# A change to a kernel

A Trainium2 kernel in Tile. Each change is traced through the code before it is run; then its result is given, and at the end why.

## The inputs

From the reference program:

~~~python
D_MODEL = 1024
BATCH = 1
SEQ = 1024
DEPTH = 1
FOX_HEADS = 8
FOX_HEAD_DIM = 64
FOX_WIDTH = FOX_HEADS * FOX_HEAD_DIM
DIFF_HEADS = 4
DIFF_QK_DIM = 64
DIFF_V_DIM = 2 * DIFF_QK_DIM
DIFF_WIDTH = DIFF_HEADS * DIFF_V_DIM
BRANCH_WIDTH = 512
N_BRANCHES = 2
BLOCK_Q = 128
ROPE_THETA = 10000.0
NORM_EPS = 1e-6
SUBLN_EPS = 1e-5
SPLIT_SIZES = [
    FOX_WIDTH,
    FOX_WIDTH,
    FOX_WIDTH,
    FOX_HEADS,
    FOX_WIDTH,
    DIFF_HEADS * 2 * DIFF_QK_DIM,
    DIFF_HEADS * 2 * DIFF_QK_DIM,
    DIFF_WIDTH,
    DIFF_WIDTH,
    N_BRANCHES * D_MODEL,
]
N_IN = sum(SPLIT_SIZES)
SPLIT_POINTS = [int(v) for v in np.cumsum(SPLIT_SIZES)[:-1]]
kernel_name = "hybrid_fox_diffattn_gated_merge"
_drawn_inputs = setup_inputs
def setup_inputs(seed: int = 0) -> dict:
    key = jax.random.key(seed)
    ks = jax.random.split(key, 13)
    f32 = jnp.float32
    x = jax.random.normal(ks[0], (BATCH, SEQ, D_MODEL), f32)
    g_pre = 1.0 + 0.1 * jax.random.normal(ks[1], (DEPTH, D_MODEL), f32)
    w_in = jax.random.normal(ks[2], (DEPTH, D_MODEL, N_IN), f32) * D_MODEL ** -0.5
    b_forget = jax.random.uniform(ks[3], (DEPTH, FOX_HEADS), f32, minval=1.0, maxval=5.0)
    lambda_q1 = 0.1 * jax.random.normal(ks[4], (DEPTH, DIFF_QK_DIM), f32)
    lambda_k1 = 0.1 * jax.random.normal(ks[5], (DEPTH, DIFF_QK_DIM), f32)
    lambda_q2 = 0.1 * jax.random.normal(ks[6], (DEPTH, DIFF_QK_DIM), f32)
    lambda_k2 = 0.1 * jax.random.normal(ks[7], (DEPTH, DIFF_QK_DIM), f32)
    g_subln = 1.0 + 0.1 * jax.random.normal(ks[8], (DEPTH, DIFF_V_DIM), f32)
    w_branch = jax.random.normal(ks[9], (DEPTH, N_BRANCHES, BRANCH_WIDTH, D_MODEL), f32) * BRANCH_WIDTH ** -0.5
    w_out = jax.random.normal(ks[10], (DEPTH, D_MODEL, D_MODEL), f32) * D_MODEL ** -0.5
    g_post = 1.0 + 0.1 * jax.random.normal(ks[11], (DEPTH, D_MODEL), f32)
    return {"x": x, "g_pre": g_pre, "w_in": w_in, "b_forget": b_forget,
            "lambda_q1": lambda_q1, "lambda_k1": lambda_k1,
            "lambda_q2": lambda_q2, "lambda_k2": lambda_k2,
            "g_subln": g_subln, "w_branch": w_branch, "w_out": w_out,
            "g_post": g_post}
def setup_inputs(seed=0):
    import zlib
    import numpy as np
    out = dict(_drawn_inputs(seed))
    spreads = {}
    factors = {'lambda_k1': 2.696, 'lambda_q2': 2.86}
    for name, (base, spread) in spreads.items():
        noise = np.random.default_rng([zlib.crc32(name.encode()), seed]).standard_normal(out[name].shape)
        drawn = base * np.exp(spread * noise) if base else spread * noise
        out[name] = __import__('jax').numpy.asarray(drawn.astype(out[name].dtype))
    for name, factor in factors.items():
        out[name] = (out[name] * factor).astype(out[name].dtype)
    return out
~~~

## The kernel

This version passes the check below. Parts that the changes do not touch are left out, as marked.

~~~python
import math
from contextlib import ExitStack
import concourse.bass as bass
import concourse.tile as tile
from concourse import mybir
from concourse.masks import make_identity
from concourse._compat import with_exitstack
F32 = mybir.dt.float32
F32R = mybir.dt.float32r
BF16 = mybir.dt.bfloat16
AF = mybir.ActivationFunctionType
ALU = mybir.AluOpType
PSUM = bass.MemoryType.PSUM
DRAM = bass.MemoryType.DRAM
P = 128
S = 1024
D = 1024
KT = D // P
NB = S // P
CH = 512
NEG = -1.0e30
SKEW = 1
YORD = ((), (0,), (1,), (2,), (3,), (4, 5), (6, 7), ())
ZFILL = ((0,), (1,), (2,), (3,), (4,), (), (5,), (6, 7))
BIG = 3.0e38
EPS = 1e-6
SUB_EPS = 1e-5
LAM_INIT = 0.8 - 0.6 * math.exp(-0.3 * 0)
QA, KA_, VA, ZA, QB, KB_, VB, ZB, GT = 0, 512, 1024, 1544, 2056, 2568, 3080, 3592, 4104
def f32(ap):
    return ap.bitcast(F32)
# ... lines 32 to 50 left out
):
    nc = tc.nc
    x2 = x[0]
    w = w_in[0]
    wb = w_branch[0]
    wo = w_out[0]
    out2 = out[0]
    const = ctx.enter_context(tc.tile_pool(name="const", bufs=1))
    small = ctx.enter_context(tc.tile_pool(name="small", bufs=4))
    dram = ctx.enter_context(tc.tile_pool(name="dram", bufs=1, space=DRAM))
    hpool = ctx.enter_context(tc.tile_pool(name="hpool", bufs=1))
    wpool = ctx.enter_context(tc.tile_pool(name="wpool", bufs=2))
    ident = const.tile([P, P], F32, name="ident")
    make_identity(nc, ident)
    identb = const.tile([P, P], BF16, name="identb")
    nc.vector.tensor_copy(identb, ident)
    maskb = const.tile([P, P], BF16, name="maskb")
# ... lines 68 to 72 left out
    mhalf = const.tile([P, 1], F32, name="mhalf")
    nc.gpsimd.memset(mhalf, -0.5)
    bf_bc = const.tile([P, 8], F32, name="bf_bc")
    gsub = const.tile([P, 1], F32, name="gsub")
    nlam = const.tile([P, 1], F32, name="nlam")
    fg = const.tile([P, NB, 8], F32, name="fg")
    hT = [[[hpool.tile([P, 4, CH], F32R, tag=f"h{part}{kh}{sh}", name=f"hT{part}{kh}{sh}")
            for sh in range(2)] for kh in range(2)] for part in range(2)]
    vb_d = dram.tile([S, 4, 256], F32, name="vb_d")
    va_d = dram.tile([S, 4, 256], F32, name="va_d")
    cum_d = dram.tile([8, S], F32, name="cum_d")
    y_d = [dram.tile([P, S], F32, name=f"y_d{t}") for t in range(8)]
    g_d = [[dram.tile([P, S], F32, name=f"g_d{d}_{b}") for b in range(2)] for d in range(KT)]
    z_d = [dram.tile([P, S], F32, name=f"z_d{t}") for t in range(8)]
    def rstd_of(dst, ss, n, eps):
        nc.gpsimd.tensor_scalar(dst, ss, 1.0 / n, eps, op0=ALU.mult, op1=ALU.add)
        nc.gpsimd.tensor_tensor(dst, dst, mhalf, op=ALU.pow)
    bigs = ExitStack()
    big = bigs.enter_context(tc.tile_pool(name="big", bufs=3))
    with ExitStack() as st:
        vw = st.enter_context(tc.tile_pool(name="vw", bufs=1))
        xp = st.enter_context(tc.tile_pool(name="xp", bufs=2))
        tps = st.enter_context(tc.tile_pool(name="tps", bufs=2, space=PSUM))
        pv1 = st.enter_context(tc.tile_pool(name="pv1", bufs=2, space=PSUM))
        g_row = vw.tile([1, D], F32, name="g_row")
        nc.sync.dma_start(g_row, g_pre[0:1])
        one1 = vw.tile([1, P], F32, name="one1")
        nc.gpsimd.memset(one1, 1.0)
        g_bc = vw.tile([P, D], F32, name="g_bc")
        for half in range(2):
            hs = slice(half * CH, (half + 1) * CH)
            tp = tps.tile([P, CH], F32, tag="tp", name=f"gbc{half}")
# ... lines 105 to 108 left out
        def load_wv(k):
            raw = xp.tile([P, 1032], F32, tag="wvraw", name=f"wvraw{k}", bufs=3)
            nc.sync.dma_start(raw[:, 0:512], w[k * P:(k + 1) * P, VB:VB + 512])
            nc.sync.dma_start(raw[:, 512:1032], w[k * P:(k + 1) * P, VA:VA + 520])
            wv_hi[k] = vw.tile([P, 1032], F32R, name=f"wvhi{k}")
            wv_lo[k] = vw.tile([P, 1032], F32R, name=f"wvlo{k}")
            for a, b in ((0, 512), (512, 1032)):
                nc.gpsimd.tensor_scalar(
                    wv_hi[k][:, a:b], raw[:, a:b], 1.0, 1.0, op0=ALU.mult, op1=ALU.mult)
                nc.vector.tensor_tensor(
                    wv_lo[k][:, a:b], raw[:, a:b], wv_hi[k][:, a:b], op=ALU.subtract)
        def x_block(i):
            xs = wpool.tile([P, D], F32, tag="wraw", name=f"xs{i}")
            nc.sync.dma_start(xs, x2[i * P:(i + 1) * P, :])
            xg = xp.tile([P, D], F32, tag="xg", name=f"xg{i}", bufs=2)
            ss = small.tile([P, 1], F32, tag="ss", name=f"ss{i}")
            nc.scalar.activation(xg, xs, AF.Square, accum_out=ss)
            rs = small.tile([P, 1], F32, tag="rs", name=f"rs{i}")
            rstd_of(rs, ss, D, EPS)
            for half in range(2):
# ... lines 129 to 131 left out
                tp = tps.tile([P, CH], F32, tag="tp", name=f"xt{i}_{half}")
# ... lines 133 to 140 left out
        def v_block(i):
# ... lines 142 to 144 left out
            ps = [
                pv1.tile([P, CH], F32, tag=f"v{n}", name=f"pv{i}_{n}")[:, 0:b - a]
# ... lines 147 to 156 left out
            sb = wpool.tile([P, 4, 256], F32R, tag="whi", name=f"vbs{i}")
# ... lines 158 to 161 left out
            sa = wpool.tile([P, 8, 128], F32R, tag="wlo", name=f"vas{i}")
# ... lines 163 to 179 left out
    def load_w(name, src, hi_act=False, lo_pool=False):
        raw = wpool.tile([P, KT, P], F32, tag="wraw", name=f"raw_{name}")
        nc.sync.dma_start(raw, src)
        hi = wpool.tile([P, KT, P], F32R, tag="whi", name=f"hi_{name}")
        lo = wpool.tile([P, KT, P], F32R, tag="wlo", name=f"lo_{name}")
        if hi_act:
            nc.scalar.copy(hi, raw)
        else:
            nc.gpsimd.tensor_scalar(hi, raw, 1.0, 1.0, op0=ALU.mult, op1=ALU.mult)
        eng = nc.gpsimd if lo_pool else nc.vector
        eng.tensor_tensor(lo, raw, hi, op=ALU.subtract)
        return hi, lo
    def w_cols(c0):
        return w[:, c0:c0 + P].rearrange("(k p) n -> p k n", p=P)
    def project(ps, wt, c):
        hi, lo = wt
        for k in range(KT):
            for a, h in ((hi, 0), (hi, 1), (lo, 0)):
                nc.tensor.matmul(
                    ps, lhsT=a[:, k, :], rhs=hT[h][k // 4][c][:, k % 4, :],
                    start=(k == 0 and a is hi and h == 0), stop=(k == KT - 1 and a is lo))
    with ExitStack() as st:
        qk = st.enter_context(tc.tile_pool(name="qk", bufs=2))
        pp = st.enter_context(tc.tile_pool(name="pp", bufs=6))
        ptp = st.enter_context(tc.tile_pool(name="ptp", bufs=3))
        stg = st.enter_context(tc.tile_pool(name="stg", bufs=2))
        pj = st.enter_context(tc.tile_pool(name="pj", bufs=2, space=PSUM))
        sps = st.enter_context(tc.tile_pool(name="sps", bufs=3, space=PSUM))
        tps = st.enter_context(tc.tile_pool(name="tps2", bufs=2, space=PSUM))
        yps = st.enter_context(tc.tile_pool(name="yps", bufs=1, space=PSUM))
        nc.sync.dma_start(gsub, g_subln.rearrange("o p -> p o"))
        nc.gpsimd.tensor_scalar(gsub, gsub, 1.0 - LAM_INIT, 1.0, op0=ALU.mult, op1=ALU.mult)
        cosT = big.tile([P, S], F32, tag="big", name="cosT")
        nc.sync.dma_start(cosT, cos_t)
        sinT = big.tile([P, S], F32, tag="big", name="sinT")
        nc.sync.dma_start(sinT, sin_t)
        dmask = big.tile([P, S], F32, tag="big", name="dmask")
# ... lines 217 to 221 left out
        def unit_proj(u):
# ... lines 223 to 225 left out
            T = {}
            for n in ("TA", "TB", "KA", "KB", "KC"):
                T[n] = qk.tile([P, S], F32R, tag=n, name=f"{n}{u}")
            def rope(ps, c, nm):
                sl = slice(c * CH, (c + 1) * CH)
                raw = stg.tile([P, CH], F32, tag="raw", name=f"raw{nm}", bufs=3)
                nc.scalar.copy(raw, ps)
                sw = stg.tile([P, CH], F32, tag="sw", name=f"sw{nm}")
                for b in range(4):
                    o = b ^ 1
                    nc.sync.dma_start(sw[b * 32:(b + 1) * 32, :], raw[o * 32:(o + 1) * 32, :])
                nc.vector.tensor_tensor(raw, raw, cosT[:, sl], op=ALU.mult)
                nc.gpsimd.tensor_tensor(sw, sw, sinT[:, sl], op=ALU.mult)
                nc.vector.tensor_tensor(raw, raw, sw, op=ALU.add)
                return raw
            def q_chunk(wt, c):
                sl = slice(c * CH, (c + 1) * CH)
                ps = pj.tile([P, CH], F32, tag="pj", name=f"pq{u}_{c}")
                project(ps, wt, c)
                src = rope(ps, c, f"q{u}_{c}") if diff else ps
                TA, TB = T["TA"], T["TB"]
                nc.scalar.copy(TA[0:64, sl], src[0:64])
                nc.vector.tensor_tensor(TA[64:128, sl], src[0:64], TA[0:64, sl], op=ALU.subtract)
                nc.scalar.copy(TB[64:128, sl], src[64:128])
                nc.vector.tensor_tensor(TB[0:64, sl], src[64:128], TB[64:128, sl], op=ALU.subtract)
            def k_chunk(wt, c):
                sl = slice(c * CH, (c + 1) * CH)
                ps = pj.tile([P, CH], F32, tag="pj", name=f"pk{u}_{c}")
                project(ps, wt, c)
                src = rope(ps, c, f"k{u}_{c}") if diff else ps
                A, B, C = T["KA"], T["KB"], T["KC"]
                nc.scalar.copy(A[0:64, sl], src[0:64])
                nc.scalar.copy(B[64:128, sl], src[64:128])
                nc.vector.tensor_tensor(C[0:64, sl], src[0:64], A[0:64, sl], op=ALU.subtract)
                nc.vector.tensor_tensor(C[64:128, sl], src[64:128], B[64:128, sl], op=ALU.subtract)
                nc.sync.dma_start(f32(A[64:128, sl]), f32(A[0:64, sl]))
                nc.sync.dma_start(f32(B[0:64, sl]), f32(B[64:128, sl]))
            box = {}
            def mk(kind, c, c0):
                def run():
                    if kind not in box:
                        box[kind] = load_w(f"{kind}{u}", w_cols(c0))
                    (q_chunk if kind == "q" else k_chunk)(box[kind], c)
                return run
# ... lines 270 to 272 left out
        def z_tasks(t):
            return spill_tasks(f"z{t}", (ZA + t * P) if t < 4 else (ZB + (t - 4) * P), z_d[t])
        def spill_tasks(nm, c0, dst):
            box = {}
            def mk(c):
                def run():
                    if not box:
                        box[0] = load_w(nm, w_cols(c0))
                    ps = pj.tile([P, CH], F32, tag="pj", name=f"p{nm}_{c}")
                    project(ps, box[0], c)
                    zs = stg.tile([P, CH], F32, tag="raw", name=f"s{nm}_{c}", bufs=3)
                    nc.scalar.copy(zs, ps)
                    nc.sync.dma_start(dst[:, c * CH:(c + 1) * CH], zs)
                return run
            return [mk(0), mk(1)]
        def pieces(i):
            n = (i + 1) * P
            if n <= CH:
                return [(0, n)]
            if n == 5 * P:
                return [(0, 3 * P), (3 * P, n)]
            return [(0, CH), (CH, n)]
        def s_row(T, m, i, bias, boff, pe_mask, nm):
            A, B = (T["TA"], T["KA"]) if m == 0 else (T["TB"], T["KB"])
            rows = slice(0, 64) if m == 0 else slice(64, 128)
            C = T["KC"]
            n = (i + 1) * P
            qs = slice(i * P, (i + 1) * P)
            pr = pp.tile([P, S], F32, tag="P", name=f"P{nm}_{m}_{i}")
            mx = small.tile([P, 2], F32, tag="mx", name=f"mx{nm}_{m}_{i}", bufs=8)
            pcs = pieces(i)
            for j, (a, b) in enumerate(pcs):
                ps = sps.tile([P, CH], F32, tag="S", name=f"S{nm}_{m}_{i}_{j}")[:, 0:b - a]
# ... lines 306 to 316 left out
            le = small.tile([P, 1], F32, tag="l", name=f"l{nm}_{m}_{i}", bufs=8)
# ... lines 318 to 321 left out
        def av(rows, g, vt, hoff, fox, evac, nm):
            yp = yps.tile([P, 2 * P], F32, tag="y", name=f"yp{nm}")
            parts = {}
            def trans(jj):
                pt = tps.tile([P, CH], F32, tag="tp", name=f"pt{nm}_{jj}")
                ph = ptp.tile([P, CH], F32R, tag="ph", name=f"ph{nm}_{jj}")
                pl = ptp.tile([P, CH], F32R, tag="pl", name=f"pl{nm}_{jj}")
# ... lines 329 to 364 left out
        def unit_attn(u, T):
            diff = u < 4
            t = u if diff else u - 4
            vt = qk.tile([P, NB, 256], F32R, tag="V", name=f"V{u}")
# ... lines 369 to 371 left out
            def load():
                nc.sync.dma_start(f32(vt), src)
                if not diff:
                    for m in range(2):
                        b = big.tile([P, S], F32, tag="big", name=f"cb{u}_{m}")
                        h = 2 * t + m
                        nc.sync.dma_start(b, cum_d[h:h + 1, :].to_broadcast([P, S]))
                        cb.append(b)
            if diff:
                def row(i, rows):
                    boff = S - (i + 1) * P
                    p1, l1 = s_row(T, 0, i, dmask, boff, False, f"d{u}")
                    p2, l2 = s_row(T, 1, i, dmask, boff, False, f"d{u}")
                    n = (i + 1) * P
                    nc.vector.tensor_tensor(l2, l2, nlam, op=ALU.mult)
                    nc.gpsimd.tensor_scalar(
                        p2[:, 0:n], p2[:, 0:n], l2, 1.0, op0=ALU.mult, op1=ALU.mult)
                    nc.vector.scalar_tensor_tensor(
                        p1[:, 0:n], p1[:, 0:n], l1, p2[:, 0:n], op0=ALU.mult, op1=ALU.add)
                    rows[i] = p1
                def evac(g):
                    def run(yp):
                        ys = stg.tile([P, 2 * P], F32, tag="ys", name=f"ys{u}_{g}")
                        nc.scalar.copy(ys, yp)
                        nc.sync.dma_start(y_d[u][:, g * 2 * P:(g + 1) * 2 * P], ys)
                    return run
# ... lines 398 to 403 left out
            else:
                ysb = {}
                def row(m, i, rows):
                    p1, l1 = s_row(T, m, i, cb[m], 0, True, f"f{u}")
                    n = (i + 1) * P
                    nc.gpsimd.tensor_scalar(
                        p1[:, 0:n], p1[:, 0:n], l1, 1.0, op0=ALU.mult, op1=ALU.mult)
                    rows[i] = p1
                def evac(m, g):
                    def run(yp):
                        if m == 0:
                            ysb[g] = stg.tile([P, 2 * P], F32, tag="ys", name=f"ys{u}_{g}")
                        tmp = stg.tile([P, 2 * P], F32, tag="yt", name=f"yt{u}_{m}_{g}", bufs=1)
                        nc.scalar.copy(tmp[64:128], yp[64:128])
                        nc.vector.tensor_tensor(
                            ysb[g][64 * m:64 * m + 64], yp[0:64], tmp[64:128], op=ALU.add)
                        if m == 1:
                            nc.sync.dma_start(y_d[u][:, g * 2 * P:(g + 1) * 2 * P], ysb[g])
                    return run
# ... lines 423 to 431 left out
        lt = pp.tile([P, 4, 64], F32, tag="P", name="lt")
        for n, v in enumerate((lq1, lk1, lq2, lk2)):
            nc.sync.dma_start(lt[:, n, :], v[0:1].to_broadcast([P, 64]))
        le = small.tile([P, 2], F32, tag="le", name="le", bufs=1)
# ... lines 436 to 443 left out
        def forget_sums():
            fgf = fg.rearrange("p a b -> p (a b)")
            fs = pp.tile([P, 4, 64], F32, tag="P", name="fs")
# ... lines 447 to 459 left out
            lf = pp.tile([8, S], F32, tag="P", name="lf")
            cum = pp.tile([8, S], F32, tag="P", name="cum")
            ones8 = pp.tile([8, S], F32, tag="P", name="ones8")
            nc.gpsimd.memset(ones8, 1.0)
            for half in range(2):
                tp = tps.tile([P, CH], F32, tag="tp", name=f"ft{half}")
# ... lines 466 to 472 left out
        T, tasks = unit_proj(0)
# ... lines 474 to 502 left out
    wx = gw.enter_context(tc.tile_pool(name="wx", bufs=2))
    tmp = gw.enter_context(tc.tile_pool(name="tmp", bufs=8))
    ydp = gw.enter_context(tc.tile_pool(name="ydp", bufs=1))
    xst = ExitStack()
    xps = xst.enter_context(tc.tile_pool(name="xps", bufs=8, space=PSUM))
    onesr = wx.tile([P, P], F32R, tag="onesr", name="onesr", bufs=1)
    nc.gpsimd.tensor_scalar(onesr, ident, 0.0, 1.0, op0=ALU.mult, op1=ALU.add)
    epsb = wx.tile([P, 1], F32, tag="epsb", name="epsb", bufs=1)
    nc.gpsimd.memset(epsb, SUB_EPS)
    def split(dst, src, hi_eng=None):
        hi, lo = dst[:, 0], dst[:, 1]
        nc.scalar.copy(hi, src)
        nc.vector.tensor_tensor(lo, src, hi, op=ALU.subtract)
    opn = [0]
    def a_operands(nm, a11, a12, a21, a22, kt, order):
        res = {}
        s = {}
        def comb(name, x, y, op):
            t = wx.tile([P, kt, P], F32, tag="comb", name=f"{name}_{nm}", bufs=3)
            (nc.gpsimd if kt == 4 else nc.vector).tensor_tensor(t, x, y, op=op)
            return t
        def src(m):
            if m in (5, 6, 3) and "1" not in s:
                s["1"] = comb("S1", a21, a22, ALU.add)
            if m in (6, 3) and "2" not in s:
                s["2"] = comb("S2", s["1"], a11, ALU.subtract)
            if m == 3:
                return comb("S4", a12, s["2"], ALU.subtract)
            if m == 7:
                return comb("S3", a11, a21, ALU.subtract)
            return {1: a11, 2: a12, 4: a22, 5: s.get("1"), 6: s.get("2")}[m]
        for m in order:
            v = src(m)
            pool, tag = ((wpool, "whi"), (wpool, "wlo"), (wx, "wop"))[opn[0] % 3]
            opn[0] += 1
            t = pool.tile([P, 2, kt, P], F32R, tag=tag, name=f"a{m}_{nm}")
            split(t, v)
            res[m] = t
        return res
    def wino(nm, a_ops, b_ops, kt, order, out11, out12, out21, out22):
        x, c = {}, {}
        def new(key):
            c[key] = tmp.tile([P, CH], F32, tag="t", name=f"c{key}_{nm}")
            return c[key]
        def add(dst, a, b):
            nc.vector.tensor_tensor(dst, a, b, op=ALU.add)
        for m in order:
            x[m] = xps.tile([P, CH], F32, tag="x", name=f"x{m}_{nm}")
            a = a_ops[m]
            bh, bl = b_ops[m]
            for k in range(kt):
                for n, (ai, bb) in enumerate(((0, bh), (0, bl), (1, bh))):
                    nc.tensor.matmul(x[m], lhsT=a[:, ai, k, :], rhs=bb[:, k, :],
                                     start=(k == 0 and n == 0), stop=(k == kt - 1 and n == 2))
            if m == 1:
                nc.scalar.copy(new("11"), x[1])
            if "u2" not in c and "11" in c and 6 in x:
                add(new("u2"), x[6], c["11"])
            if "12" not in c and "u2" in c and 5 in x:
                add(new("12"), x[5], c["u2"])
            if "u3" not in c and "12" in c and 7 in x:
                c["u3"] = c["u2"]
                add(c["u3"], x[7], c["u3"])
                add(new("22"), x[5], c["u3"])
                out22(c["22"])
            if 2 in x and "u2" in c and out11:
                add(c["11"], x[2], c["11"])
                out11(c["11"])
                out11 = None
            if 3 in x and "12" in c and out12:
                add(c["12"], x[3], c["12"])
                out12(c["12"])
                out12 = None
            if 4 in x and "22" in c and out21:
                add(c["u3"], x[4], c["u3"])
                out21(c["u3"])
                out21 = None
        assert not (out11 or out12 or out21)
    tst = ExitStack()
    tpool = tst.enter_context(tc.tile_pool(name="tpool", bufs=1))
    yz = {}
    def y_load(t):
        g = t // 2
        if t % 2 == 0:
            if t < 4:
                yz[g] = ydp.tile([P, 2, S], F32, tag=f"yd{g}", name=f"yd{g}")
            else:
                yz[g] = hpool.tile([P, 2, S], F32, tag=f"h{g - 2}01", name=f"yf{g}")
        nc.sync.dma_start(yz[g][:, t % 2, :], y_d[t])
    def y_work(t, c):
        ys = yz[t // 2][:, t % 2, c * CH:(c + 1) * CH]
        zs = tmp.tile([P, CH], F32, tag="t", name=f"zs{t}_{c}")
        nc.sync.dma_start(zs, z_d[(t + 4) % 8][:, c * CH:(c + 1) * CH])
        if t < 4:
            sq = tmp.tile([P, CH], F32, tag="t", name=f"sq{t}_{c}")
            nc.scalar.activation(sq, ys, AF.Square)
            sr = wx.tile([P, 2, CH], F32R, tag="wop", name=f"sr{t}_{c}")
            split(sr, sq)
            ps = xps.tile([P, CH], F32, tag="x", name=f"ssq{t}_{c}")
            for part in range(2):
                nc.tensor.matmul(ps, lhsT=onesr, rhs=sr[:, part], start=(part == 0), stop=(part == 1))
            nc.scalar.activation(sq, ps, AF.Sqrt, bias=epsb, scale=1.0 / P)
            nc.vector.reciprocal(sq, sq)
            nc.vector.scalar_tensor_tensor(ys, ys, gsub, sq, op0=ALU.mult, op1=ALU.mult)
        nc.gpsimd.tensor_tensor(ys, ys, zs, op=ALU.mult)
        nc.scalar.activation(zs, zs, AF.Sigmoid)
        nc.vector.tensor_tensor(ys, ys, zs, op=ALU.mult)
    def gate_out(d, br, c, g, src):
        nc.scalar.activation(g, src, AF.Sigmoid)
        nc.sync.dma_start(g_d[d][br][:, c * CH:(c + 1) * CH], g)
    def gates_plain(d):
        for br in range(2):
            wt = load_w(f"g{br}_{d}", w_cols(GT + br * D + d * P), True, True)
            for c in range(2):
                ps = xps.tile([P, CH], F32, tag="x", name=f"pg{d}_{br}_{c}")
                project(ps, wt, c)
                gate_out(d, br, c, tmp.tile([P, CH], F32, tag="t", name=f"g{d}_{br}_{c}"), ps)
    hB = {1: (0, 0), 2: (1, 0), 3: (1, 1)}
    b_ops = {m: (hT[0][kh][sh], hT[1][kh][sh]) for m, (kh, sh) in hB.items()}
    def h_combinations():
        for m in (5, 6, 7, 4):
            b_ops[m] = tuple(
                tpool.tile([P, 4, CH], F32R, tag=f"T{m}{part}", name=f"T{m}{part}")
                for part in range(2))
        for k in range(4):
            def full(kh, sh):
                t = tmp.tile([P, CH], F32, tag="t", name=f"f{kh}{sh}_{k}")
                nc.gpsimd.tensor_tensor(t, hT[0][kh][sh][:, k, :], hT[1][kh][sh][:, k, :], op=ALU.add)
                return t
            def parts(m, t):
                hi, lo = (b_ops[m][part][:, k, :] for part in range(2))
                nc.scalar.copy(hi, t)
                nc.vector.tensor_tensor(lo, t, hi, op=ALU.subtract)
            f12, f11, f22, f21 = full(0, 1), full(0, 0), full(1, 1), full(1, 0)
            nc.vector.tensor_tensor(f11, f12, f11, op=ALU.subtract)
            parts(5, f11)
            nc.vector.tensor_tensor(f11, f22, f11, op=ALU.subtract)
            parts(6, f11)
            nc.vector.tensor_tensor(f12, f22, f12, op=ALU.subtract)
            parts(7, f12)
            nc.vector.tensor_tensor(f21, f21, f11, op=ALU.subtract)
            parts(4, f21)
    def gates_pair(d, order):
        raw = []
        for br in range(2):
            r = wpool.tile([P, KT, P], F32, tag="wraw", name=f"raw{d}_{br}")
            nc.sync.dma_start(r, w_cols(GT + br * D + d * P))
            raw.append(r)
        a = a_operands(f"g{d}", raw[0][:, 0:4], raw[0][:, 4:8], raw[1][:, 0:4], raw[1][:, 4:8], 4, order)
        wino(f"g{d}", a, b_ops, 4, order,
             *(lambda t, br=br, c=c: gate_out(d, br, c, t, t) for br in range(2) for c in range(2)))
    ORD = (1, 6, 5, 7, 2, 3, 4)
# ... lines 655 to 658 left out
    for d in range(1, KT):
# ... lines 660 to 663 left out
        for t in YORD[d]:
            for c in range(2):
                y_work(t, c)
    tst.close()
    mpool = gw.enter_context(tc.tile_pool(name="mpool", bufs=1))
    mg = mpool.tile([P, KT, S], F32, name="mg")
    eslots = [(mpool, f"e{n}") for n in range(4)]
    hslots = [(hpool, f"h{part}{kh}{sh}") for kh, sh in ((0, 0), (1, 0), (1, 1)) for part in range(2)]
    def y_combinations(br, slots):
        lo, hi = (yz[2], yz[3]) if br == 0 else (yz[0], yz[1])
        b11, b12, b21, b22 = lo[:, :, 0:CH], lo[:, :, CH:S], hi[:, :, 0:CH], hi[:, :, CH:S]
        res = {}
        def parts(m, src):
            pool, tag = slots.pop(0)
            t = pool.tile([P, 2, 2, CH], F32R, tag=tag, name=f"y{m}_{br}")
            split(t, src)
            res[m] = (t[:, 0], t[:, 1])
        parts(1, b11)
        t1 = wx.tile([P, 2, CH], F32, tag="tt", name=f"t1_{br}", bufs=1)
        nc.vector.tensor_tensor(t1, b12, b11, op=ALU.subtract)
        parts(5, t1)
        nc.vector.tensor_tensor(t1, b22, t1, op=ALU.subtract)
        parts(6, t1)
        nc.vector.tensor_tensor(t1, b21, t1, op=ALU.subtract)
        parts(4, t1)
        t3 = wx.tile([P, 2, CH], F32, tag="tt", name=f"t3_{br}", bufs=1)
        nc.vector.tensor_tensor(t3, b22, b12, op=ALU.subtract)
        parts(7, t3)
        parts(2, b21)
        parts(3, b22)
        return res
    def branch_pair(br, p, yb):
        raw = wpool.tile([P, 2, 4, P], F32, tag="wraw", name=f"rawb{br}_{p}")
        for n in range(2):
            d = 2 * p + n
            nc.sync.dma_start(
                raw[:, n], wb[br][:, d * P:(d + 1) * P].rearrange("(k p) n -> p k n", p=P))
        a = a_operands(f"b{br}_{p}", raw[:, 0, 0:2], raw[:, 0, 2:4], raw[:, 1, 0:2], raw[:, 1, 2:4], 2, ORD)
        def out(n, c):
            d = 2 * p + n
            m = mg[:, d, c * CH:(c + 1) * CH]
            def run(t):
                if br == 1:
                    nc.sync.dma_start(m, g_d[d][1][:, c * CH:(c + 1) * CH])
                    nc.gpsimd.tensor_tensor(m, t, m, op=ALU.mult)
                else:
                    g = tmp.tile([P, CH], F32, tag="t", name=f"ga{d}_{c}")
                    nc.sync.dma_start(g, g_d[d][0][:, c * CH:(c + 1) * CH])
                    nc.gpsimd.tensor_tensor(g, t, g, op=ALU.mult)
                    (nc.vector if n == c else nc.gpsimd).tensor_tensor(m, m, g, op=ALU.add)
            return run
        wino(f"b{br}_{p}", a, yb, 2, ORD, out(0, 0), out(0, 1), out(1, 0), out(1, 1))
    ybr = y_combinations(1, eslots + hslots[0:3])
    for p in range(4):
        branch_pair(1, p, ybr)
    yar = y_combinations(0, hslots[3:6] + eslots)
    for p in range(4):
        branch_pair(0, p, yar)
    xst.close()
    with ExitStack() as st:
        ops = st.enter_context(tc.tile_pool(name="ops", bufs=8, space=PSUM))
        gp_bc = wx.tile([P, D], F32, tag="tt", name="gp_bc", bufs=1)
        nc.sync.dma_start(gp_bc, g_post[0:1].to_broadcast([P, D]))
        wslots = [(ydp, "yd0"), (ydp, "yd1"), hslots[0], hslots[1], hslots[2], (hpool, "h001"), (hpool, "h101"), hslots[3]]
        wo_t = {}
        for q in range(4):
            for part in range(2):
                pool, tag = wslots[2 * q + part]
                wo_t[part, q] = pool.tile([P, 2, D], F32R, tag=tag, name=f"wo{part}_{q}")
            for k in (2 * q, 2 * q + 1):
                raw = wpool.tile([P, D], F32, tag="wraw", name=f"wor{k}")
                nc.sync.dma_start(raw, wo[k * P:(k + 1) * P, :])
                hi, lo = wo_t[0, q][:, k % 2], wo_t[1, q][:, k % 2]
                nc.gpsimd.tensor_scalar(hi, raw, 1.0, 1.0, op0=ALU.mult, op1=ALU.mult)
                nc.vector.tensor_tensor(lo, raw, hi, op=ALU.subtract)
        def m_parts(i):
            res = []
            src = mg[:, :, i * P:(i + 1) * P]
            hi = wpool.tile([P, KT, P], F32R, tag="whi", name=f"mh{i}")
            lo = wpool.tile([P, KT, P], F32R, tag="wlo", name=f"ml{i}")
            nc.scalar.copy(hi, src)
            nc.vector.tensor_tensor(lo, src, hi, op=ALU.subtract)
            return hi, lo
        def finish(i, ps):
            sl = slice(i * P, (i + 1) * P)
            ss = small.tile([P, 2], F32, tag="oss", name=f"oss{i}")
            xs, o = [], []
            for e in range(2):
                es = slice(e * CH, (e + 1) * CH)
                xs.append(tmp.tile([P, CH], F32, tag="t", name=f"ox{i}_{e}"))
                nc.sync.dma_start(xs[e], x2[sl, es])
                o.append(tmp.tile([P, CH], F32, tag="t", name=f"oo{i}_{e}"))
                nc.scalar.activation(o[e], ps[e], AF.Square, accum_out=ss[:, e:e + 1])
            rs = small.tile([P, 1], F32, tag="ors", name=f"ors{i}")
            nc.vector.tensor_tensor(rs, ss[:, 0:1], ss[:, 1:2], op=ALU.add)
            rstd_of(rs, rs, D, EPS)
            for e in range(2):
                es = slice(e * CH, (e + 1) * CH)
                nc.vector.scalar_tensor_tensor(
                    o[e], ps[e], rs, gp_bc[:, es], op0=ALU.mult, op1=ALU.mult)
                eng = nc.vector if i == NB - 1 and e == 1 else nc.gpsimd
                eng.tensor_tensor(o[e], o[e], xs[e], op=ALU.add)
                nc.sync.dma_start(out2[sl, es], o[e])
        for grp in ((0, 1), (2, 3), (4, 5), (6,), (7,)):
            ps, mp = {}, {}
            for i in grp:
                mp[i] = m_parts(i)
                for e in range(2):
                    ps[i, e] = ops.tile([P, CH], F32, tag="o", name=f"po{i}_{e}")
            order = [(k, e) for k in range(KT) for e in range(2)]
            if len(grp) == 1:
                order.sort(key=lambda ke: ke[1])
            for k, e in order:
                for i in grp:
                    for a, b in ((0, 0), (0, 1), (1, 0)):
                        nc.tensor.matmul(
                            ps[i, e], lhsT=mp[i][a][:, k, :],
                            rhs=wo_t[b, k // 2][:, k % 2, e * CH:(e + 1) * CH],
                            start=(k == 0 and a == 0 and b == 0), stop=(k == KT - 1 and a == 1))
            for i in grp:
                finish(i, [ps[i, 0], ps[i, 1]])
    gw.close()
_INS = ["x", "g_pre", "w_in", "b_forget", "lambda_q1", "lambda_k1", "lambda_q2", "lambda_k2",
        "g_subln", "w_branch", "w_out", "g_post"]
_OUTS = [((1, 1024, 1024), "float32")]
def _rope_tables():
    import numpy as np
    pos = np.arange(S, dtype=np.float32)
    inv = (10000.0 ** (-np.arange(0, 64, 2, dtype=np.float32) / np.float32(64)).astype(np.float64)).astype(np.float32)
    ang = (pos[:, None] * inv[None, :]).astype(np.float64)
    c = np.cos(ang).astype(np.float32).T
    s = np.sin(ang).astype(np.float32).T
    return np.ascontiguousarray(np.concatenate([c, c, c, c])), np.ascontiguousarray(np.concatenate([-s, s, -s, s]))
def kernel(**inputs):
# ... lines 798 to 804 left out
    for name in _INS:
        a = _np.ascontiguousarray(inputs[name])
        arrays[f"in_{name}_dram"] = a
        args.append(nc.dram_tensor(f"in_{name}_dram", a.shape, _mybir.dt.from_np(a.dtype), kind="ExternalInput").ap())
    for name, a in zip(("cos", "sin"), _rope_tables()):
        arrays[f"in_{name}_dram"] = a
        args.append(nc.dram_tensor(f"in_{name}_dram", a.shape, _mybir.dt.from_np(a.dtype), kind="ExternalInput").ap())
    for i, (shape, dtype) in enumerate(_OUTS):
        dt = _mybir.dt.from_np(_np.dtype(dtype))
        args.append(nc.dram_tensor(f"out_{i}_dram", shape, dt, kind="ExternalOutput").ap())
# ... lines 815 to 819 left out
~~~

## The check

Each version is built for the chip and then run in the instruction-level simulator with its race detector on. The run must end, and the outputs must be finite and agree with the reference within bounds. A version can fail by a data race, a semaphore race, a deadlock, NaN or inf, wrong values, a read of memory that it has not written, or a refusal by the build. The simulator fills memory that was never written with NaN and refuses most reads of bytes that still belong to an earlier tile. Tile gives a tile its slot at its first write; tiles of one tag take their slots in the order in which the code first writes them, while other ready work may be reordered; a deadlock over slots is found when the kernel is built.

## Change 1, to the kernel above

~~~diff
--- before.py
+++ after.py
@@ -20,7 +20,8 @@
 CH = 512
 NEG = -1.0e30
 SKEW = 1
-YORD = ((), (0,), (1,), (2,), (3,), (4, 5), (6, 7), ())
+YORD = ((), ((0, 0),), ((0, 1), (1, 0)), ((1, 1), (2, 0)), ((2, 1), (4, 0), (4, 1)),
+        ((3, 0), (5, 0), (5, 1)), ((3, 1), (6, 0), (6, 1), (7, 0), (7, 1)), ())
 ZFILL = ((0,), (1,), (2,), (3,), (4,), (), (5,), (6, 7))
 BIG = 3.0e38
 EPS = 1e-6
@@ -509,37 +510,33 @@
     nc.gpsimd.tensor_scalar(onesr, ident, 0.0, 1.0, op0=ALU.mult, op1=ALU.add)
     epsb = wx.tile([P, 1], F32, tag="epsb", name="epsb", bufs=1)
     nc.gpsimd.memset(epsb, SUB_EPS)
-    def split(dst, src, hi_eng=None):
+    def split(dst, src, eng=nc.vector):
         hi, lo = dst[:, 0], dst[:, 1]
         nc.scalar.copy(hi, src)
-        nc.vector.tensor_tensor(lo, src, hi, op=ALU.subtract)
+        eng.tensor_tensor(lo, src, hi, op=ALU.subtract)
     opn = [0]
-    def a_operands(nm, a11, a12, a21, a22, kt, order):
-        res = {}
-        s = {}
-        def comb(name, x, y, op):
-            t = wx.tile([P, kt, P], F32, tag="comb", name=f"{name}_{nm}", bufs=3)
-            (nc.gpsimd if kt == 4 else nc.vector).tensor_tensor(t, x, y, op=op)
-            return t
-        def src(m):
-            if m in (5, 6, 3) and "1" not in s:
-                s["1"] = comb("S1", a21, a22, ALU.add)
-            if m in (6, 3) and "2" not in s:
-                s["2"] = comb("S2", s["1"], a11, ALU.subtract)
-            if m == 3:
-                return comb("S4", a12, s["2"], ALU.subtract)
-            if m == 7:
-                return comb("S3", a11, a21, ALU.subtract)
-            return {1: a11, 2: a12, 4: a22, 5: s.get("1"), 6: s.get("2")}[m]
-        for m in order:
-            v = src(m)
+    def left_operands(nm, a11, a12, a21, a22):
+        comb = {}
+        def combine(name, x, y, op):
+            if name not in comb:
+                comb[name] = wx.tile([P, 4, P], F32, tag="comb", name=f"{name}_{nm}")
+                nc.gpsimd.tensor_tensor(comb[name], x, y, op=op)
+            return comb[name]
+        def s1():
+            return combine("S1", a21, a22, ALU.add)
+        def s2():
+            return combine("S2", s1(), a11, ALU.subtract)
+        def get(m):
+            v = {1: lambda: a11, 2: lambda: a12, 4: lambda: a22, 5: s1, 6: s2,
+                 3: lambda: combine("S4", a12, s2(), ALU.subtract),
+                 7: lambda: combine("S3", a11, a21, ALU.subtract)}[m]()
             pool, tag = ((wpool, "whi"), (wpool, "wlo"), (wx, "wop"))[opn[0] % 3]
             opn[0] += 1
-            t = pool.tile([P, 2, kt, P], F32R, tag=tag, name=f"a{m}_{nm}")
-            split(t, v)
-            res[m] = t
-        return res
-    def wino(nm, a_ops, b_ops, kt, order, out11, out12, out21, out22):
+            t = pool.tile([P, 2, 4, P], F32R, tag=tag, name=f"a{m}_{nm}")
+            split(t, v, nc.gpsimd if m in (2, 4) else nc.vector)
+            return t
+        return get
+    def wino(nm, left, right, order, out11, out12, out21, out22):
         x, c = {}, {}
         def new(key):
             c[key] = tmp.tile([P, CH], F32, tag="t", name=f"c{key}_{nm}")
@@ -547,13 +544,12 @@
         def add(dst, a, b):
             nc.vector.tensor_tensor(dst, a, b, op=ALU.add)
         for m in order:
+            a = left(m)
             x[m] = xps.tile([P, CH], F32, tag="x", name=f"x{m}_{nm}")
-            a = a_ops[m]
-            bh, bl = b_ops[m]
-            for k in range(kt):
-                for n, (ai, bb) in enumerate(((0, bh), (0, bl), (1, bh))):
-                    nc.tensor.matmul(x[m], lhsT=a[:, ai, k, :], rhs=bb[:, k, :],
-                                     start=(k == 0 and n == 0), stop=(k == kt - 1 and n == 2))
+            for k in range(4):
+                for n, (ai, bi) in enumerate(((0, 0), (0, 1), (1, 0))):
+                    nc.tensor.matmul(x[m], lhsT=a[:, ai, k, :], rhs=right[m][bi][k],
+                                     start=(k == 0 and n == 0), stop=(k == 3 and n == 2))
             if m == 1:
                 nc.scalar.copy(new("11"), x[1])
             if "u2" not in c and "11" in c and 6 in x:
@@ -577,7 +573,11 @@
                 add(c["u3"], x[4], c["u3"])
                 out21(c["u3"])
                 out21 = None
+            yield
         assert not (out11 or out12 or out21)
+    def run_all(*gens):
+        for _ in zip(*gens):
+            pass
     tst = ExitStack()
     tpool = tst.enter_context(tc.tile_pool(name="tpool", bufs=1))
     yz = {}
@@ -618,19 +618,20 @@
                 project(ps, wt, c)
                 gate_out(d, br, c, tmp.tile([P, CH], F32, tag="t", name=f"g{d}_{br}_{c}"), ps)
     hB = {1: (0, 0), 2: (1, 0), 3: (1, 1)}
-    b_ops = {m: (hT[0][kh][sh], hT[1][kh][sh]) for m, (kh, sh) in hB.items()}
+    h_ops = {m: [[hT[part][kh][sh][:, k, :] for k in range(4)] for part in range(2)]
+             for m, (kh, sh) in hB.items()}
     def h_combinations():
         for m in (5, 6, 7, 4):
-            b_ops[m] = tuple(
-                tpool.tile([P, 4, CH], F32R, tag=f"T{m}{part}", name=f"T{m}{part}")
-                for part in range(2))
+            ts = [tpool.tile([P, 4, CH], F32R, tag=f"T{m}{part}", name=f"T{m}{part}")
+                  for part in range(2)]
+            h_ops[m] = [[t[:, k, :] for k in range(4)] for t in ts]
         for k in range(4):
             def full(kh, sh):
                 t = tmp.tile([P, CH], F32, tag="t", name=f"f{kh}{sh}_{k}")
                 nc.gpsimd.tensor_tensor(t, hT[0][kh][sh][:, k, :], hT[1][kh][sh][:, k, :], op=ALU.add)
                 return t
             def parts(m, t):
-                hi, lo = (b_ops[m][part][:, k, :] for part in range(2))
+                hi, lo = h_ops[m][0][k], h_ops[m][1][k]
                 nc.scalar.copy(hi, t)
                 nc.vector.tensor_tensor(lo, t, hi, op=ALU.subtract)
             f12, f11, f22, f21 = full(0, 1), full(0, 0), full(1, 1), full(1, 0)
@@ -648,9 +649,10 @@
             r = wpool.tile([P, KT, P], F32, tag="wraw", name=f"raw{d}_{br}")
             nc.sync.dma_start(r, w_cols(GT + br * D + d * P))
             raw.append(r)
-        a = a_operands(f"g{d}", raw[0][:, 0:4], raw[0][:, 4:8], raw[1][:, 0:4], raw[1][:, 4:8], 4, order)
-        wino(f"g{d}", a, b_ops, 4, order,
-             *(lambda t, br=br, c=c: gate_out(d, br, c, t, t) for br in range(2) for c in range(2)))
+        left = left_operands(f"g{d}", raw[0][:, 0:4], raw[0][:, 4:8], raw[1][:, 0:4], raw[1][:, 4:8])
+        run_all(wino(f"g{d}", left, h_ops, order,
+                     *(lambda t, br=br, c=c: gate_out(d, br, c, t, t)
+                       for br in range(2) for c in range(2))))
     ORD = (1, 6, 5, 7, 2, 3, 4)
     h_combinations()
     gates_plain(0)
@@ -661,127 +663,124 @@
             for t in range(4, 8):
                 y_load(t)
         gates_pair(d, ORD if d < KT - 1 else (7, 5, 6, 4, 1, 2, 3))
-        for t in YORD[d]:
-            for c in range(2):
-                y_work(t, c)
+        for t, c in YORD[d]:
+            y_work(t, c)
     tst.close()
     mpool = gw.enter_context(tc.tile_pool(name="mpool", bufs=1))
     mg = mpool.tile([P, KT, S], F32, name="mg")
-    eslots = [(mpool, f"e{n}") for n in range(4)]
-    hslots = [(hpool, f"h{part}{kh}{sh}") for kh, sh in ((0, 0), (1, 0), (1, 1)) for part in range(2)]
-    def y_combinations(br, slots):
-        lo, hi = (yz[2], yz[3]) if br == 0 else (yz[0], yz[1])
-        b11, b12, b21, b22 = lo[:, :, 0:CH], lo[:, :, CH:S], hi[:, :, 0:CH], hi[:, :, CH:S]
-        res = {}
-        def parts(m, src):
-            pool, tag = slots.pop(0)
-            t = pool.tile([P, 2, 2, CH], F32R, tag=tag, name=f"y{m}_{br}")
-            split(t, src)
-            res[m] = (t[:, 0], t[:, 1])
-        parts(1, b11)
-        t1 = wx.tile([P, 2, CH], F32, tag="tt", name=f"t1_{br}", bufs=1)
-        nc.vector.tensor_tensor(t1, b12, b11, op=ALU.subtract)
-        parts(5, t1)
-        nc.vector.tensor_tensor(t1, b22, t1, op=ALU.subtract)
-        parts(6, t1)
-        nc.vector.tensor_tensor(t1, b21, t1, op=ALU.subtract)
-        parts(4, t1)
-        t3 = wx.tile([P, 2, CH], F32, tag="tt", name=f"t3_{br}", bufs=1)
-        nc.vector.tensor_tensor(t3, b22, b12, op=ALU.subtract)
-        parts(7, t3)
-        parts(2, b21)
-        parts(3, b22)
-        return res
-    def branch_pair(br, p, yb):
-        raw = wpool.tile([P, 2, 4, P], F32, tag="wraw", name=f"rawb{br}_{p}")
-        for n in range(2):
-            d = 2 * p + n
-            nc.sync.dma_start(
-                raw[:, n], wb[br][:, d * P:(d + 1) * P].rearrange("(k p) n -> p k n", p=P))
-        a = a_operands(f"b{br}_{p}", raw[:, 0, 0:2], raw[:, 0, 2:4], raw[:, 1, 0:2], raw[:, 1, 2:4], 2, ORD)
-        def out(n, c):
-            d = 2 * p + n
-            m = mg[:, d, c * CH:(c + 1) * CH]
+    hslot = {(kh, sh): [(hpool, f"h{part}{kh}{sh}") for part in range(2)]
+             for kh in range(2) for sh in range(2)}
+    eslot = [(mpool, f"e{n}") for n in range(4)]
+    def slot(s, shape, dtype, name):
+        return s[0].tile(shape, dtype, tag=s[1], name=name)
+    yT = {}
+    for g, ss in ((2, eslot[0:2]), (3, eslot[2:4]), (0, hslot[0, 0]), (1, hslot[1, 0])):
+        yT[g] = [slot(ss[part], [P, 2, S], F32R, f"yT{part}_{g}") for part in range(2)]
+        for j in range(2):
+            nc.scalar.copy(yT[g][0][:, j], yz[g][:, j])
+            nc.vector.tensor_tensor(yT[g][1][:, j], yz[g][:, j], yT[g][0][:, j], op=ALU.subtract)
+    def branch(d, br, wt, c):
+        ps = xps.tile([P, CH], F32, tag="x", name=f"pb{d}_{br}_{c}")
+        sl = slice(c * CH, (c + 1) * CH)
+        hi, lo = wt
+        for k in range(4):
+            g = k // 2 + (2 if br == 0 else 0)
+            kk = br * 4 + k
+            for a, h in ((hi, 0), (hi, 1), (lo, 0)):
+                nc.tensor.matmul(
+                    ps, lhsT=a[:, kk, :], rhs=yT[g][h][:, k % 2, sl],
+                    start=(k == 0 and a is hi and h == 0), stop=(k == 3 and a is lo))
+        return ps
+    def merge(d, br, c, ps):
+        sl = slice(c * CH, (c + 1) * CH)
+        m = mg[:, d, sl]
+        if br == 0:
+            nc.sync.dma_start(m, g_d[d][0][:, sl])
+            nc.vector.tensor_tensor(m, ps, m, op=ALU.mult)
+        else:
+            g = tmp.tile([P, CH], F32, tag="t", name=f"gb{d}_{c}")
+            nc.sync.dma_start(g, g_d[d][1][:, sl])
+            nc.vector.tensor_tensor(g, ps, g, op=ALU.mult)
+            nc.gpsimd.tensor_tensor(m, m, g, op=ALU.add)
+    for d in range(KT):
+        wbr = load_w(f"br{d}", wb[:, :, d * P:(d + 1) * P].rearrange("a (k p) n -> p (a k) n", p=P), True, True)
+        for br in range(2):
+            for c in range(2):
+                merge(d, br, c, branch(d, br, wbr, c))
+    r_slots = {(1, 1): (ydp, "yd0"), (1, 2): (ydp, "yd1"), (2, 2): hslot[0, 1][0], (2, 1): hslot[0, 1][1]}
+    r = {}
+    for kh, eh in r_slots:
+        r[kh, eh] = slot(r_slots[kh, eh], [P, 4, CH], F32, f"wo{kh}{eh}")
+        nc.sync.dma_start(
+            r[kh, eh],
+            wo[(kh - 1) * CH:kh * CH, (eh - 1) * CH:eh * CH].rearrange("(k p) e -> p k e", p=P))
+    wo_ops = {}
+    def wo_parts(m, src, slots):
+        ts = [slot(ss, [P, 4, CH], F32R, f"wo_op{m}{part}") for part, ss in enumerate(slots)]
+        for j in range(2):
+            js = slice(2 * j, 2 * j + 2)
+            nc.scalar.copy(ts[0][:, js], src[:, js])
+            nc.vector.tensor_tensor(ts[1][:, js], src[:, js], ts[0][:, js], op=ALU.subtract)
+        wo_ops[m] = [[t[:, k, :] for k in range(4)] for t in ts]
+    def wo_sub(dst, a, b):
+        for j in range(2):
+            js = slice(2 * j, 2 * j + 2)
+            nc.gpsimd.tensor_tensor(dst[:, js], a[:, js], b[:, js], op=ALU.subtract)
+    wo_parts(1, r[1, 1], hslot[1, 1])
+    wo_sub(r[1, 1], r[1, 2], r[1, 1])
+    wo_parts(5, r[1, 1], eslot[0:2])
+    wo_sub(r[1, 1], r[2, 2], r[1, 1])
+    wo_parts(6, r[1, 1], eslot[2:4])
+    wo_sub(r[1, 2], r[2, 2], r[1, 2])
+    wo_parts(7, r[1, 2], hslot[0, 0])
+    wo_sub(r[1, 1], r[2, 1], r[1, 1])
+    wo_parts(4, r[1, 1], hslot[1, 0])
+    wo_parts(2, r[2, 1], [r_slots[1, 2], r_slots[1, 1]])
+    hi3 = slot(r_slots[2, 1], [P, 4, CH], F32R, "wo_op30")
+    lo3 = [wpool.tile([P, 2, CH], F32R, tag="wraw", name=f"wo_op31{j}") for j in range(2)]
+    for j in range(2):
+        js = slice(2 * j, 2 * j + 2)
+        nc.scalar.copy(hi3[:, js], r[2, 2][:, js])
+        nc.vector.tensor_tensor(lo3[j], r[2, 2][:, js], hi3[:, js], op=ALU.subtract)
+    wo_ops[3] = [[hi3[:, k, :] for k in range(4)], [lo3[k // 2][:, k % 2, :] for k in range(4)]]
+    gp_bc = wx.tile([P, D], F32, tag="gp", name="gp_bc", bufs=1)
+    nc.sync.dma_start(gp_bc, g_post[0:1].to_broadcast([P, D]))
+    def finish(i, o):
+        sl = slice(i * P, (i + 1) * P)
+        ss = small.tile([P, 2], F32, tag="oss", name=f"oss{i}")
+        xs = []
+        for e in range(2):
+            es = slice(e * CH, (e + 1) * CH)
+            xs.append(tmp.tile([P, CH], F32, tag="ox", name=f"ox{i}_{e}", bufs=2))
+            nc.scalar.activation(xs[e], o[e], AF.Square, accum_out=ss[:, e:e + 1])
+            nc.sync.dma_start(xs[e], x2[sl, es])
+        rs = small.tile([P, 1], F32, tag="ors", name=f"ors{i}")
+        nc.vector.tensor_tensor(rs, ss[:, 0:1], ss[:, 1:2], op=ALU.add)
+        rstd_of(rs, rs, D, EPS)
+        for e in range(2):
+            es = slice(e * CH, (e + 1) * CH)
+            nc.vector.scalar_tensor_tensor(
+                o[e], o[e], rs, gp_bc[:, es], op0=ALU.mult, op1=ALU.mult)
+            eng = nc.vector if i == NB - 1 and e == 0 else nc.gpsimd
+            eng.tensor_tensor(o[e], o[e], xs[e], op=ALU.add)
+            nc.sync.dma_start(out2[sl, es], o[e])
+    def out_pair(i, order):
+        got = {}
+        def out(n, e):
             def run(t):
-                if br == 1:
-                    nc.sync.dma_start(m, g_d[d][1][:, c * CH:(c + 1) * CH])
-                    nc.gpsimd.tensor_tensor(m, t, m, op=ALU.mult)
-                else:
-                    g = tmp.tile([P, CH], F32, tag="t", name=f"ga{d}_{c}")
-                    nc.sync.dma_start(g, g_d[d][0][:, c * CH:(c + 1) * CH])
-                    nc.gpsimd.tensor_tensor(g, t, g, op=ALU.mult)
-                    (nc.vector if n == c else nc.gpsimd).tensor_tensor(m, m, g, op=ALU.add)
+                got[n, e] = t
+                if (n, 1 - e) in got:
+                    finish(i + 4 * n, [got[n, 0], got[n, 1]])
             return run
-        wino(f"b{br}_{p}", a, yb, 2, ORD, out(0, 0), out(0, 1), out(1, 0), out(1, 1))
-    ybr = y_combinations(1, eslots + hslots[0:3])
-    for p in range(4):
-        branch_pair(1, p, ybr)
-    yar = y_combinations(0, hslots[3:6] + eslots)
-    for p in range(4):
-        branch_pair(0, p, yar)
+        def blk(n, kh):
+            return mg[:, 4 * kh:4 * kh + 4, (i + 4 * n) * P:(i + 4 * n + 1) * P]
+        left = left_operands(f"o{i}", blk(0, 0), blk(0, 1), blk(1, 0), blk(1, 1))
+        return wino(f"o{i}", left, wo_ops, order, out(0, 0), out(0, 1), out(1, 0), out(1, 1))
+    OORD = (1, 6, 5, 7, 4, 2, 3)
+    run_all(out_pair(0, OORD), out_pair(1, OORD))
+    run_all(out_pair(2, ORD))
+    run_all(out_pair(3, (1, 6, 5, 2, 3, 7, 4)))
     xst.close()
-    with ExitStack() as st:
-        ops = st.enter_context(tc.tile_pool(name="ops", bufs=8, space=PSUM))
-        gp_bc = wx.tile([P, D], F32, tag="tt", name="gp_bc", bufs=1)
-        nc.sync.dma_start(gp_bc, g_post[0:1].to_broadcast([P, D]))
-        wslots = [(ydp, "yd0"), (ydp, "yd1"), hslots[0], hslots[1], hslots[2], (hpool, "h001"), (hpool, "h101"), hslots[3]]
-        wo_t = {}
-        for q in range(4):
-            for part in range(2):
-                pool, tag = wslots[2 * q + part]
-                wo_t[part, q] = pool.tile([P, 2, D], F32R, tag=tag, name=f"wo{part}_{q}")
-            for k in (2 * q, 2 * q + 1):
-                raw = wpool.tile([P, D], F32, tag="wraw", name=f"wor{k}")
-                nc.sync.dma_start(raw, wo[k * P:(k + 1) * P, :])
-                hi, lo = wo_t[0, q][:, k % 2], wo_t[1, q][:, k % 2]
-                nc.gpsimd.tensor_scalar(hi, raw, 1.0, 1.0, op0=ALU.mult, op1=ALU.mult)
-                nc.vector.tensor_tensor(lo, raw, hi, op=ALU.subtract)
-        def m_parts(i):
-            res = []
-            src = mg[:, :, i * P:(i + 1) * P]
-            hi = wpool.tile([P, KT, P], F32R, tag="whi", name=f"mh{i}")
-            lo = wpool.tile([P, KT, P], F32R, tag="wlo", name=f"ml{i}")
-            nc.scalar.copy(hi, src)
-            nc.vector.tensor_tensor(lo, src, hi, op=ALU.subtract)
-            return hi, lo
-        def finish(i, ps):
-            sl = slice(i * P, (i + 1) * P)
-            ss = small.tile([P, 2], F32, tag="oss", name=f"oss{i}")
-            xs, o = [], []
-            for e in range(2):
-                es = slice(e * CH, (e + 1) * CH)
-                xs.append(tmp.tile([P, CH], F32, tag="t", name=f"ox{i}_{e}"))
-                nc.sync.dma_start(xs[e], x2[sl, es])
-                o.append(tmp.tile([P, CH], F32, tag="t", name=f"oo{i}_{e}"))
-                nc.scalar.activation(o[e], ps[e], AF.Square, accum_out=ss[:, e:e + 1])
-            rs = small.tile([P, 1], F32, tag="ors", name=f"ors{i}")
-            nc.vector.tensor_tensor(rs, ss[:, 0:1], ss[:, 1:2], op=ALU.add)
-            rstd_of(rs, rs, D, EPS)
-            for e in range(2):
-                es = slice(e * CH, (e + 1) * CH)
-                nc.vector.scalar_tensor_tensor(
-                    o[e], ps[e], rs, gp_bc[:, es], op0=ALU.mult, op1=ALU.mult)
-                eng = nc.vector if i == NB - 1 and e == 1 else nc.gpsimd
-                eng.tensor_tensor(o[e], o[e], xs[e], op=ALU.add)
-                nc.sync.dma_start(out2[sl, es], o[e])
-        for grp in ((0, 1), (2, 3), (4, 5), (6,), (7,)):
-            ps, mp = {}, {}
-            for i in grp:
-                mp[i] = m_parts(i)
-                for e in range(2):
-                    ps[i, e] = ops.tile([P, CH], F32, tag="o", name=f"po{i}_{e}")
-            order = [(k, e) for k in range(KT) for e in range(2)]
-            if len(grp) == 1:
-                order.sort(key=lambda ke: ke[1])
-            for k, e in order:
-                for i in grp:
-                    for a, b in ((0, 0), (0, 1), (1, 0)):
-                        nc.tensor.matmul(
-                            ps[i, e], lhsT=mp[i][a][:, k, :],
-                            rhs=wo_t[b, k // 2][:, k % 2, e * CH:(e + 1) * CH],
-                            start=(k == 0 and a == 0 and b == 0), stop=(k == KT - 1 and a == 1))
-            for i in grp:
-                finish(i, [ps[i, 0], ps[i, 1]])
     gw.close()
 _INS = ["x", "g_pre", "w_in", "b_forget", "lambda_q1", "lambda_k1", "lambda_q2", "lambda_k2",
         "g_subln", "w_branch", "w_out", "g_post"]
~~~

### Trace

**Step 1, the hunks in order.**
- `YORD` becomes (t, c) pairs, consumed by `for t, c in YORD[d]: y_work(t, c)`.
- `split` takes an engine for its subtract.
- `left_operands` replaces `a_operands`. Operands are made lazily by `get(m)`, and tag "comb" in `wx` loses `bufs=3`. Tags "whi", "wlo" and "wop" are still taken in rotation.
- `wino` becomes a generator that yields after each product, and `run_all` zips generators.
- `h_ops` lists per-k slices. `gates_pair` runs one generator.
- The branch stage is now plain matmuls: `yT` in e0..e3, h000, h100, h010 and h110, PSUM tag "x", and `merge` into `mg`.
- `w_out` becomes a seven-product scheme: raw blocks in yd0, yd1, h001 and h101, operands in hpool and mpool, `lo3` in "wraw".
- `finish` uses tags "ox" (2 bufs) and "gp". The `ops` PSUM pool is gone.
- `out_pair` calls: pairs 0 and 1 zipped with `OORD`, then pair 2, then pair 3.

**Step 2, `YORD`.** Units 0 to 3 get (0,0) (0,1) (1,0) (1,1) (2,0) (2,1) (3,0) (3,1). Units 4 to 7 get both halves each. All sixteen are present once. The guard of the `y_load` calls is left out in part; `for t in range(4, 8): y_load(t)` is printed, its condition is not.

**Step 3, space.** Growth is about 2 KiB, but the total may be near the limit, so it is added in bytes per partition. Printed const tiles: 512+256+256+4×32+256 = 1408. small: 1056 over its printed tags. hpool: 65536. wpool: 6×4096 = 24576. wx: wop 8192, comb 2×2048, onesr 512, epsb 32, gp 4096 = 16928. tmp: 16384 plus ox 4096 = 20480. ydp: 16384. mpool: mg 32768 plus four 8192 = 65536. The sum is 211904. The Trainium skill's SBUF page gives about 208 KiB usable, which is 212992. The printed tiles fit with about 1,000 to spare; const lines 68 to 72 are left out.

**Step 4, branch operands.** `wb[:, :, d*P:(d+1)*P].rearrange("a (k p) n -> p (a k) n")` has k step 128 rows and a step 512 rows = 4×128, so (a k) is one dim of 8. That matches `kk = br * 4 + k`. Does `g` name the right y? Branch 0 uses `yz[2]`, `yz[3]`, as the old `lo, hi` did for br 0, and branch 1 uses `yz[0]`, `yz[1]`. In `merge`, br 0 writes m by DMA and multiplies, and br 1 adds; br 0 precedes br 1 for every d. `nc.vector.tensor_tensor(m, ps, m)` has one PSUM input, which is legal, and GpSimd sees only SBUF.

**Step 5, slots of the `w_out` operands.** `r[1,1]` in yd0 follows `yz[0]`, whose last reader is the `yT[0]` split. h001 and h101 held `yz[2]` and `yz[3]`, read by `yT[2]` and `yT[3]`. `wo_parts(2, r[2,1], [yd1, yd0])` needs r12 and r11 dead: r12's last reader is `wo_parts(7)`, r11's is `wo_parts(4)`, both earlier. `hi3` in h101 needs r21 dead, whose last reader is `wo_parts(2)`. Operands 5, 6, 7 and 4 wait for the `yT` reads, all in branch code above. No cycle appears here.

**Step 6, products.** `wo_sub` forms b12−b11, b22−that, b22−b12 and b21−T6, the same recipe as the h combinations. The accumulation uses `start=(k == 0 and n == 0)` with one PSUM tile per product. The values agree with the earlier scheme.

**Step 7, "comb" with one generator.** `wx` is opened with `bufs=2`, and `comb[name] = wx.tile([P, 4, P], F32, tag="comb", ...)` names no bufs, so there are two slots. With `ORD` = (1,6,5,7,2,3,4): m=6 makes S1 and S2, filling both. m=5 reads S1 for the last time. m=7 writes S3 into S1's slot. m=3 writes S4 = a12 − S2; S2 must be alive, and S3's slot is free after split 7. For d=7, (7,5,6,4,1,2,3): S3, S1; S2 takes S3's slot; S4 takes S1's. A single generator lives within two slots.

**Step 8, "comb" with two generators.** `run_all(out_pair(0, OORD), out_pair(1, OORD))` advances pair 0 by one product, then pair 1. `OORD` = (1,6,5,7,4,2,3). First trip, m=1: no comb tile. Second trip, m=6 of pair 0: S1_o0 and S2_o0 fill both slots. Then m=6 of pair 1: S1_o1, then S2_o1. Later trips: S3_o0, S3_o1, and on the last trip S4_o0, S4_o1. That is the first-write order on the tag.

Can S1_o1 get a slot? S1_o0 is still wanted by m=5 of pair 0, later in the code. Other ready work may move ahead, so that split's target is checked. Seven gate pairs of seven operands leave `opn` at 49, so the out operands begin at index 1: a1_o0 wlo, a1_o1 wop, a6_o0 whi, a6_o1 wlo, a5_o0 wop. a5_o0 follows only a1_o1 in "wop", which has two slots, so it can be written early. S1_o0 is then dead and S1_o1 takes its slot.

Can S2_o1 get a slot? It is computed as `combine("S2", s1(), a11, ALU.subtract)`, so it reads S1_o1, which therefore holds one slot. The other holds S2_o0. Who reads S2_o0 last? `3: lambda: combine("S4", a12, s2(), ALU.subtract)`, on pair 0's seventh product. S4_o0 is itself a comb tile, behind S2_o1 on the same tag, and it too needs a slot.

So S2_o1 waits for S2_o0's release, that release waits for S4_o0's write, and S4_o0 waits behind S2_o1. Neither slot can come free. Three tiles must be alive at once (S2_o0, S1_o1, S2_o1) in two slots.

**Step 9, could reordering escape?** S1_o1's last reader includes S2_o1 itself, so its slot cannot free first. S4_o0 cannot pass S2_o1, as tiles of one tag are first written in code order. The cycle holds on every schedule.

**Step 10, remaining places.** Tag "t" for two generators: 11, u2, 12 and 22 each is 8 tiles in 8 slots, with u3 reusing u2; `finish` works in place and takes "ox" separately, so this fits. PSUM "x": eight slots, with each product consumed by its own or a near later product. `zip` stops when pair 0 ends, so pair 1's final assert is skipped, but its seven products have already run.

**Step 11, weighing.** The two-slot "comb" tag shared by the zipped output pairs is a certain cycle, and such a cycle over slots is found while the kernel is built, before any value is computed. The tight space total is the only competitor ahead of it, and the printed tiles fit. The forecast is a deadlock at S2_o1.

Verdict before the run: it deadlocks (chance of passing: 4 in 100).

### Result

The version deadlocked.

~~~text
DeadlockException: Deadlock detected!
Tile S2_o1_8561 (needed by I-8562, InstTensorTensor from kernel.py::523) is waiting for a slot of tag 'comb' of pool 'wx' (bufs=2); all of that tag's slots are held by S1_o1_8559, S2_o0_8539.
Tile a2_o1_8744 (needed by I-8745, InstTensorCopy from kernel.py::515) is waiting for a slot of tag 'whi' of pool 'wpool' (bufs=2); all of that tag's slots are held by a4_o0_8659, a5_o1_8599.
If the tiles on a line above must be live at the same time, raise bufs= for their tag or give some of them another tag.
  line 814, in kernel: with _tile.TileContext(nc, schedule_with_timeline_sim=True) as tc:
~~~

## Trying a fix

Steps 8 and 9 found this: the message names S2_o1 waiting on "comb" (bufs=2), held by S1_o1 and S2_o0. The "whi" line follows: a5_o1's product and a4_o0's product both stand behind pair 1's blocked product 6. A third slot's 2048 bytes exceed step 3's spare of about 1,000, so dead h001 serves.

~~~diff
--- before.py
+++ after.py
@@ -516,9 +516,10 @@
         eng.tensor_tensor(lo, src, hi, op=ALU.subtract)
     opn = [0]
-    def left_operands(nm, a11, a12, a21, a22):
+    def left_operands(nm, a11, a12, a21, a22, s2_slot=None):
         comb = {}
         def combine(name, x, y, op):
             if name not in comb:
-                comb[name] = wx.tile([P, 4, P], F32, tag="comb", name=f"{name}_{nm}")
+                pool, tag = s2_slot if s2_slot and name == "S2" else (wx, "comb")
+                comb[name] = pool.tile([P, 4, P], F32, tag=tag, name=f"{name}_{nm}")
                 nc.gpsimd.tensor_tensor(comb[name], x, y, op=op)
             return comb[name]
@@ -775,5 +776,6 @@
         def blk(n, kh):
             return mg[:, 4 * kh:4 * kh + 4, (i + 4 * n) * P:(i + 4 * n + 1) * P]
-        left = left_operands(f"o{i}", blk(0, 0), blk(0, 1), blk(1, 0), blk(1, 1))
+        left = left_operands(f"o{i}", blk(0, 0), blk(0, 1), blk(1, 0), blk(1, 1),
+                             r_slots[2, 2] if i == 1 else None)
         return wino(f"o{i}", left, wo_ops, order, out(0, 0), out(0, 1), out(1, 0), out(1, 1))
     OORD = (1, 6, 5, 7, 4, 2, 3)
~~~

S2_o1 takes h001 once r[2,2] has been read by `wo_sub`, `hi3` and `lo3`, none of which needs an output product. S1_o1 then dies after a5_o1, and S3_o0, S3_o1, S4_o0 and S4_o1 pass through two "comb" slots. No bytes are added. The remaining risk is a fault that the deadlock hid, such as a race; a pass is likely. Chance of passing: 83 in 100.

The patched version passed the check.

The pass confirms that S2_o1 outside "comb" ends the deadlock and that this version fits; it was not run on a chip. The patch cures the fault for the check and keeps the interleaving. It adds a wait: S2_o1, and with it pair 1's second product, now waits for the copies and subtracts of `wo_ops[3]`, needed only on the last trip. The other `run_all` calls pass one generator each.

## Why change 1 failed

The rule comes from the stated check: tiles of one tag are first written in code order, and each waits for a free slot. A wait in which every holder's release depends on the waiting write can never end. Before the change the old `comb` asked for `bufs=3` and `a_operands` built the operands of one pair at a time; the change dropped that argument, so the tag fell back to the two slots of `wx`, and interleaved two pairs.

On a chip. The build stops while the instructions are being ordered, so no program exists and nothing reaches a chip.

The trace in hindsight. Steps 8 and 9 decided it, and they hold: the waiter and its two holders came out as traced. The index count of step 8 holds as well, since operand a2_o1 falls in "whi", as the message shows. That secondary wait was not traced. Step 1's list of the operand pools is short, as operand 2 lies in `ydp` ("yd1" and "yd0"), which step 5 has right.

Step 3's total, 211904 with about 1,000 to spare, recounts, but const lines 68 to 72 are left out; the patched version has the same printed total. Step 2 left the hidden guard of `y_load` open. The patched version keeps the lines of steps 4 to 6 and step 10's "t" and PSUM tags, and its pass settles those in the simulator. The trace named no second fault.

To carry over. When a change interleaves pieces of work that share a slot tag, or leaves the tag fewer slots, list the first writes of that tag in the new order and count the tiles that must be alive together, including an input of the waiting write and any tile whose last reader writes, or waits for, a later tile of the tag. Check too that a dropped `bufs=` does not fall back to a smaller pool default.
